# A change to a kernel

A Trainium2 kernel in Tile for eight cores. Each change is traced through the code before it is run; then its result is given, and at the end why.

## The inputs

From the reference program:

~~~python
D_MODEL = 2048
BATCH = 1
SEQ = 512
DEPTH = 2
HEAD_DIM = 128
N_MIX_HEADS = 8
GDN_QK_HEADS = 4
MIX_WIDTH = N_MIX_HEADS * HEAD_DIM
GDN_QK_WIDTH = GDN_QK_HEADS * HEAD_DIM
N_MEM = 256
MEM_HEADS = 4
MEM_WIDTH = MEM_HEADS * HEAD_DIM
CONV_WIDTH = 4
GDN_CHUNK = 64
SB_BLOCK = 128
SB_SUB = 32
PEER_HEADS = 4
PEER_NKEYS = 128
PEER_EXPERTS = PEER_NKEYS * PEER_NKEYS
PEER_QDIM = 256
PEER_HALF = PEER_QDIM // 2
PEER_HALF_TOPK = 16
PEER_TOPK = 8
PEER_BLOCK = 128
N_MIXERS = 2
N_GDN_LAYERS = (DEPTH + 1) // 2
N_SB_LAYERS = DEPTH // 2
DN_ALPHA = (2.0 * DEPTH) ** 0.25
DN_BETA = (8.0 * DEPTH) ** -0.25
LN_EPS = 1e-5
RMS_EPS = 1e-6
GDN_CONV_CH = 2 * GDN_QK_WIDTH + MIX_WIDTH
GDN_IN = 2 * GDN_QK_WIDTH + 2 * MIX_WIDTH + 2 * N_MIX_HEADS + MEM_WIDTH
SB_IN = 3 * MIX_WIDTH + MEM_WIDTH
kernel_name = 'hybrid_gdn_stickbreak_peer_deepnorm'
~~~

The reference program's inputs, by name, type and shape, before any split over the cores:

~~~text
x: bfloat16 [1, 512, 2048]
mem: bfloat16 [1, 256, 2048]
gdn_w_in: bfloat16 [1, 2048, 3600]
gdn_conv: bfloat16 [1, 4, 2048]
gdn_a_log: bfloat16 [1, 8]
gdn_dt_bias: bfloat16 [1, 8]
gdn_onorm: bfloat16 [1, 128]
sb_w_in: bfloat16 [1, 2048, 3584]
mem_w_kv: bfloat16 [2, 2048, 1024]
w_out: bfloat16 [2, 1536, 2048]
ln_mix_g: bfloat16 [2, 2048]
ln_mix_b: bfloat16 [2, 2048]
peer_w_q: bfloat16 [2, 2048, 1024]
peer_keys: bfloat16 [2, 2, 128, 128]
peer_u: bfloat16 [2, 16384, 2048]
peer_v: bfloat16 [2, 16384, 2048]
ln_ffn_g: bfloat16 [2, 2048]
ln_ffn_b: bfloat16 [2, 2048]
~~~

## The kernel

This version passes the check below. Parts that the changes do not touch are left out, as marked.

~~~python
import math
from concourse import mybir
import concourse.bass as bass
from concourse.kernels.custom_comms.mesh import tile_mesh_allgather_device, tile_mesh_alltoall_device
AX = ("core_a", "core_b", "hbm")
ALU = mybir.AluOpType
AF = mybir.ActivationFunctionType
F32 = mybir.dt.float32
BF = mybir.dt.bfloat16
U32 = mybir.dt.uint32
I32 = mybir.dt.int32
P = 128
# ... lines 13 to 18 stand in the diff
        "mem_w_kv": (None, None, AX),
        "mem": (None, AX, None),
        "gdn_a_log": (None, AX),
# ... lines 22 to 25 left out
def kernel(tc, ins, outs):
    nc = tc.nc
    with (
        tc.tile_pool(name="const", bufs=1) as cp,
        tc.tile_pool(name="work", bufs=1) as wp,
        tc.tile_pool(name="psum", bufs=8, space=bass.MemoryType.PSUM) as pp,
    ):
        emit(tc, nc, ins, outs, cp, wp, pp)
def emit(tc, nc, ins, outs, cp, wp, pp):
    X = mybir.AxisListType.X
    nc.scalar.preload_act_table_set("natural_log_exp_and_others")
    def bank(dtype=F32, shape=None):
# ... lines 38 to 44 stand in the diff
    gdn_cm = tc.tile_pool(name="gdn", bufs=1)
    gp = gdn_cm.__enter__()
    ident = cp.tile([P, P], BF, name="ident")
    nc.gpsimd.memset(ident[:], 0.0)
    nc.gpsimd.affine_select(out=ident[:], in_=ident[:], pattern=[[-1, P]], compare_op=ALU.not_equal, fill=1.0, base=0, channel_multiplier=1)
    x_in = ins["x"]
    win = ins["gdn_w_in"]
    w0 = win[0]
    conv = ins["gdn_conv"]
    xt = [slotA([P, 2048]) for _ in range(4)]
    for t in range(4):
        nc.sync.dma_start(out=xt[t][:], in_=x_in[0, t * P:(t + 1) * P, :])
    spid = nc.sync.partition_id()
    sqh = spid // 2
    cw = gp.tile([13, P], BF, name="cw")
    nc.sync.dma_start(out=cw[0:4, :], in_=conv[0, :, bass.ds(sqh * 128, 128)])
    nc.sync.dma_start(out=cw[4:8, :], in_=conv[0, :, bass.ds(sqh * 128 + 512, 128)])
    nc.sync.dma_start(out=cw[8:12, :], in_=conv[0, :, bass.ds(spid * 128 + 1024, 128)])
    wba = gp.tile([P, 16, 32], BF, name="wba")
    nc.vector.memset(wba[:], 0.0)
    nc.scalar.dma_start(out=wba[:, :, 0:16], in_=w0[:, 3072:3088].rearrange("(k p) c -> p k c", p=P))
    nc.scalar.dma_start(out=cw[12:13, :], in_=ins["gdn_onorm"][0:1, :])
    alog = gp.tile([P, 2], BF, name="alog")
    nc.scalar.dma_start(out=alog[:, 0:1], in_=ins["gdn_a_log"][0].partition_broadcast(P))
    nc.scalar.dma_start(out=alog[:, 1:2], in_=ins["gdn_dt_bias"][0].partition_broadcast(P))
    def load_cols(b, src2d, off, ncols):
        nc.sync.dma_start(out=b[:], in_=src2d[:, bass.ds(off, ncols)].rearrange("(k p) c -> p k c", p=P))
        return b
    wk_ = load_cols(slotA([P, 16, 128]), w0, sqh * 128 + 512, 128)
    wq_ = load_cols(slotA([P, 16, 128]), w0, sqh * 128, 128)
    wv_ = load_cols(slotA([P, 16, 128]), w0, spid * 128 + 1024, 128)
    memr = gp.tile([32, 2048], BF, name="Ul")
    nc.scalar.dma_start(out=memr[:], in_=ins["mem"][0, :, :])
    xown = []
# ... lines 79 to 105 stand in the diff
            b = slotB([P, 2, 1024])
            nc.sync.dma_start(out=b[:], in_=ins["peer_w_q"][l, i * 256:(i + 1) * 256, :].rearrange("(k p) c -> p k c", p=P))
            r.append(b)
        return r
    def gconst(name, shape, dtype, pool=cp):
        return pool.tile(shape, dtype, name=name)
# ... lines 112 to 118 left out
    mstr = gconst("mstr", [P, P], BF)
    nc.gpsimd.memset(mstr[:], 0.0)
    nc.gpsimd.affine_select(out=mstr[:], in_=mstr[:], pattern=[[1, P]], compare_op=ALU.is_gt, fill=NEG, base=0, channel_multiplier=-1)
# ... lines 122 to 125 left out
    for n in range(2):
        nc.gpsimd.tensor_copy(id4[:, n, :], ident[:])
# ... lines 128 to 130 left out
    ntri = gconst("ntri", [P, P], BF)
    nc.gpsimd.memset(ntri[:], -1.0)
    nc.gpsimd.affine_select(out=ntri[:], in_=ntri[:], pattern=[[-1, P]], compare_op=ALU.is_ge, fill=0.0, base=0, channel_multiplier=1)
    nones = gconst("nones", [P, P], BF)
    nc.gpsimd.memset(nones[:], -1.0)
    mul01 = gconst("mul01", [P, P], F32)
# ... lines 137 to 140 left out
    epsl = gconst("epsl", [P, 4], F32)
# ... lines 142 to 144 left out
    ppid = nc.tensor.partition_id()
    def evac(i, out, in_):
        if i % 2:
            nc.scalar.copy(out=out, in_=in_)
        else:
            nc.vector.tensor_copy(out, in_)
    man = tc.manual_schedule(engines={mybir.EngineType.PE})
    man.__enter__()
    xT = gp.tile([P, 16, 512], BF, name="xT")
    for t in range(4):
        for g in range(2):
            ps = bank(BF, [P, 8, P])
            for j in range(8):
                nc.tensor.transpose(ps[:, j, :], xt[t][:, (g * 8 + j) * P:(g * 8 + j + 1) * P], ident[:])
            evac(g if t < 3 else 0, xT[:, g * 8:(g + 1) * 8, t * P:(t + 1) * P], ps[:])
    cps = bank(BF, [P, 13])
    nc.tensor.transpose(cps[:], cw[:], ident[0:13, 0:13])
# ... lines 162 to 164 left out
    diag = slotB([P, 12, P])
    for i in [4, 5, 6, 7, 0, 1, 2, 3, 8, 9, 10, 11]:
        nc.gpsimd.tensor_scalar(out=diag[:, i, :], in0=ident[:], scalar1=cwT[:, i:i + 1], scalar2=0.0, op0=ALU.mult, op1=ALU.add)
    mps = bank(BF, [P, 16, 32])
    for j in range(16):
        nc.tensor.transpose(mps[:, j, :], memr[:, bass.DynSlice(j, P, step=16)], ident[0:32, 0:32])
    memTs = gp.tile([P, 16, 32], BF, name="memTs")
    nc.vector.tensor_copy(memTs[:], mps[:])
# ... lines 173 to 181 stand in the diff
            b = slotB([P, 16, P])
# ... lines 183 to 191 stand in the diff
    nc.vector.tensor_tensor(out=hs32[:], in0=hs32[:], in1=ident[:, 96:128], op=ALU.add)
    hs32b = gconst("hs32b", [P, 32], BF)
    nc.vector.tensor_copy(hs32b[:], hs32[:])
    quad = gconst("quad", [P, 4, 32], F32)
    nc.vector.tensor_scalar(out=quad[:], in0=hs32[:].unsqueeze(1).to_broadcast([P, 4, 32]), scalar1=1.0 / 2048, scalar2=None, op0=ALU.mult)
    sel4 = gconst("sel4", [P, 4, 4, 32], BF)
    nc.gpsimd.tensor_copy(sel4[:], ident[:].rearrange("p (q t) -> p q t", q=4).unsqueeze(2).to_broadcast([P, 4, 4, 32]))
# ... lines 199 to 208 left out
    for i in range(4):
        for c in range(4):
            kb = c * 4 + i
            nc.tensor.matmul(ba_ps[c * 32:(c + 1) * 32, :], lhsT=wba[:, kb, :], rhs=xT[:, kb, :], start=(i == 0), stop=(i == 3))
    ba = gp.tile([P, 512], F32, name="KA")
    nc.scalar.copy(out=ba[:], in_=ba_ps[:])
    def proj(w, ps, rng=range(16)):
        for kb in rng:
            nc.tensor.matmul(ps[:], lhsT=w[:, kb, :], rhs=xT[:, kb, :], start=(kb == 0), stop=(kb == 15))
# ... lines 218 to 226 left out
    def padded(ps, i):
        pb = gp.tile([P, 515], BF, name="pb%d" % i)
        nc.gpsimd.memset(pb[:, 0:3], 0.0)
        nc.scalar.copy(out=pb[:, 3:515], in_=ps[:])
# ... lines 231 to 295 left out
        ps = bank()
# ... lines 297 to 306 left out
    r1 = row_bcast(0, mstr)
# ... lines 308 to 313 left out
    nc.vector.tensor_tensor(out=U[:], in0=e1[:], in1=g1[:], op=ALU.mult)
# ... lines 315 to 319 left out
    for l in range(7):
        eng = nc.vector if l < 4 else nc.gpsimd
        eng.tensor_tensor(out=Ul(l), in0=U[:], in1=lmask[:, l:l + 1, :].to_broadcast([P, 4, P]), op=ALU.mult)
    ecol = gp.tile([P, 4, 4], F32, name="ecol")
    nc.gpsimd.tensor_scalar(out=ecol[:, 0, :], in0=spc[:, 4:8], scalar1=-1.0, scalar2=0.0, op0=ALU.mult, op1=ALU.add)
    nc.gpsimd.tensor_copy(ecol[:, 1, :], lc[:, 0:4])
    nc.gpsimd.tensor_tensor(out=ecol[:, 2, :], in0=lc[:, 8:12], in1=gcum, op=ALU.subtract)
    nc.gpsimd.tensor_copy(ecol[:, 3, :], lc[:, 8:12])
    eexp = gp.tile([P, 4, 4], F32, name="eexp")
# ... lines 329 to 340 stand in the diff
            y = bank(F32, [P, 2, P])
            for i in range(2):
                nc.tensor.matmul(y[:, i, :], lhsT=Ul(l)[:, hf * 2 + i, :], rhs=(ident[:] if l == 0 else Pm[hf][:, i, :]), start=True, stop=True)
            z = gp.tile([P, 2, P], BF, name="invz", bufs=4)
            nc.vector.scalar_tensor_tensor(out=z[:], in0=y[:], scalar=-1.0, in1=id4[:], op0=ALU.mult, op1=ALU.add)
            zz.append(z)
        return zz
    def inv_pq(l, zz):
        for hf in range(2):
            z = zz[hf]
            if l == 0:
                Pm[hf] = z
                q0 = gp.tile([P, 2, P], BF, name="invq", bufs=4)
                nc.vector.tensor_tensor(out=q0[:], in0=id4[:], in1=Ul(0)[:, hf * 2:hf * 2 + 2, :], op=ALU.subtract)
                Qm[hf] = q0
                continue
            if l < 6:
# ... lines 358 to 361 left out
                nc.scalar.copy(out=p1[:], in_=pn[:])
# ... lines 363 to 367 left out
            evac(hf, q1[:], qn[:])
            Qm[hf] = q1
    fills = []
    def fill(k=1):
# ... lines 372 to 428 stand in the diff
    env = {}
    def f_sq():
        env["sq"] = silu(cvq)
    def f_qn():
        env["qn"] = normed(env["sq"], 0, SCALE)
# ... lines 434 to 436 left out
    def f_r3():
        env["e2"] = decay(row_bcast(4, minc))
    def f_g2():
        qh_ = env["qn"]
# ... lines 441 to 443 left out
        nc.gpsimd.tensor_tensor(out=eqqg[:, 1], in0=qh_[:], in1=eqqg[:, 0], op=ALU.mult)
        nc.vector.tensor_tensor(out=KA[:, :, 128:256], in0=env["e2"][:], in1=g2[:], op=ALU.mult)
    def f_v(a, b):
        proj(wv_, psv, range(a, b))
    def f_cv():
        pbv = padded(psv, 2)
        env["cvv"] = pbv
    def f_cv2():
        cv = conv(env["cvv"], 2)
        vh = gp.tile([P, 4, P], BF, name="silu2")
        silu(cv, vh[:].rearrange("p a b -> p (a b)"))
        env["vh"] = vh
    zps = bank()
    def f_z(a, b):
        proj(wz_, zps, range(a, b))
    def bc(i):
        return eexp[:, i, :].unsqueeze(2).to_broadcast([P, 4, P])
    def f_tk():
        tk = bank(BF, [P, 4, P])
        for n in range(4):
            nc.tensor.transpose(tk[:, n, :], kh_[:, n, :], ident[:])
        nc.vector.tensor_tensor(out=VK[:, :, 128:256], in0=tk[:], in1=bc(1), op=ALU.mult)
        nc.vector.tensor_tensor(out=KA[:, :, 0:128], in0=tk[:], in1=bc(2), op=ALU.mult)
    def f_tv():
        tv = bank(BF, [P, 4, P])
        for n in range(4):
            nc.tensor.transpose(tv[:, n, :], env["vh"][:, n, :], ident[:])
        nc.vector.tensor_tensor(out=VK[:, :, 0:128], in0=tv[:], in1=bc(0), op=ALU.mult)
    kvmine = gp.tile([P, 2, 256], BF, name="kvmine")
    kvps = {}
    def f_kv(l, c):
        if c == 0:
            kvps[l] = bank(F32, [P, 256])
        ps = kvps[l]
        for kb in range(c * 8, c * 8 + 8):
# ... lines 479 to 495 stand in the diff
        [lambda: f_kv(0, 0)],
        [f_cv2, f_qn],
        [lambda: f_kv(0, 1), f_tk],
# ... lines 499 to 503 left out
        [lambda: f_z(6, 10), lambda: next(ma)],
# ... lines 505 to 513 left out
    silu(zps, z2[:])
    uw = gp.tile([P, 4, 256], BF, name="uw")
    for hf in range(2):
        ps = bank(F32, [P, 2, 256])
        for i in range(2):
            nc.tensor.matmul(ps[:, i, :], lhsT=Qm[hf][:, i, :], rhs=VK[:, hf * 2 + i, :], start=True, stop=True)
        for i in range(2):
            evac(i, uw[:, hf * 2 + i, :], ps[:, i, :])
    GT = gp.tile([P, 4, P], BF, name="pb2")
    AT = gp.tile([P, 4, P], BF, name="silu2")
    ops = bank(F32, [P, 4, P])
    S = [None] * 4
    bps = bank(F32, [P, 3, P])
    xps = {}
    def mk_x(n):
        ps = bank(F32, [P, 256])
        nc.tensor.matmul(ps[:], lhsT=uw[:, n, 128:256], rhs=KA[:, n, :], start=True, stop=True)
        if n < 3:
            nc.vector.scalar_tensor_tensor(out=AT[:, n, :], in0=ident[:], scalar=eexp[:, 3, n:n + 1], in1=ps[:, 0:128], op0=ALU.mult, op1=ALU.subtract)
        nc.vector.tensor_tensor(out=GT[:, n, :], in0=eqqg[:, 1, n, :], in1=ps[:, 128:256], op=ALU.subtract)
    def mk_s(n):
        nc.tensor.matmul(bps[:, n, :], lhsT=KA[:, n, 0:128], rhs=uw[:, n, 0:128], start=True, stop=(n == 0))
        if n > 0:
            nc.tensor.matmul(bps[:, n, :], lhsT=AT[:, n, :], rhs=S[n][:], start=False, stop=True)
        s_ = gp.tile([P, P], BF, name="state", bufs=3)
        nc.scalar.copy(out=s_[:], in_=bps[:, n, :])
        S[n + 1] = s_
    def mk_o(n):
        nc.tensor.matmul(ops[:, n, :], lhsT=uw[:, n, 0:128], rhs=KA[:, n, 128:256], start=True, stop=(n == 0))
        if n > 0:
            nc.tensor.matmul(ops[:, n, :], lhsT=S[n][:], rhs=GT[:, n, :], start=False, stop=True)
# ... lines 545 to 548 left out
    mk_s(1)
    mk_x(3)
    mk_o(1)
# ... lines 552 to 558 stand in the diff
    ofl = ops[:].rearrange("p a b -> p (a b)")
    nc.scalar.activation(osq[:], ofl, AF.Square)
    sps = bank()
    nc.tensor.matmul(sps[:], lhsT=onesb[:], rhs=osq[:], start=True, stop=True)
    ot = gp.tile([P, 512], F32, name="th", bufs=3)
    nc.vector.scalar_tensor_tensor(out=ot[:], in0=z2[:], scalar=onh, in1=ofl, op0=ALU.mult, op1=ALU.mult)
# ... lines 565 to 588 stand in the diff
        return d
# ... lines 590 to 596 stand in the diff
            r.append(t)
        return r
# ... lines 599 to 605 stand in the diff
        nc.scalar.activation(scr[:], r[:], AF.Square, accum_out=m2[:, 1:2])
        yield
        ps = bank(F32, [P, 2])
        nc.tensor.matmul(ps[:], lhsT=quadm, rhs=m2[:], start=True, stop=True)
        mm = wp.tile([P, 2], F32, name="lnmm", bufs=2)
        nc.vector.tensor_copy(mm[:], ps[:])
        var = wp.tile([P, 1], F32, name="lnvar", bufs=2)
        nc.vector.scalar_tensor_tensor(out=var[:], in0=mm[:, 0:1], scalar=mm[:, 0:1], in1=mm[:, 1:2], op0=ALU.mult, op1=ALU.subtract)
        nc.vector.tensor_scalar(out=var[:], in0=var[:], scalar1=-1.0, scalar2=1.0e-5, op0=ALU.mult, op1=ALU.add)
        rs = wp.tile([P, 1], F32, name="lnrs", bufs=2)
        nc.gpsimd.tensor_tensor(out=rs[:], in0=var[:], in1=epsl[:, 2:3], op=ALU.pow)
        nc.vector.scalar_tensor_tensor(out=r[:], in0=r[:], scalar=mm[:, 0:1], in1=g[:], op0=ALU.subtract, op1=ALU.mult)
        yield
        xo = wp.tile([P, 512], BF, name="xres", bufs=4)
        nc.vector.scalar_tensor_tensor(out=xo[:], in0=r[:], scalar=rs[:], in1=b[:], op0=ALU.mult, op1=ALU.add)
        res.append(xo)
    def warm(n):
# ... lines 623 to 636 stand in the diff
            q, j = kb // 4, kb % 4
            for h in range(4):
                nc.tensor.matmul(qp[h * 32:(h + 1) * 32, :], lhsT=xTo[:, j, q, :], rhs=wpq[kb // 2][:, kb % 2, h * 256:(h + 1) * 256], start=(kb == 0), stop=(kb == 15))
        yield
        qs = wp.tile([P, 2, P], BF, name="pq", bufs=2)
        nc.vector.tensor_copy(qs[:].rearrange("p a b -> p (a b)"), qp[:])
        tp = bank(BF, [P, 2, P])
        for j in range(2):
            nc.tensor.transpose(tp[:, j, :], qs[:, j, :], ident[:])
        yield
        qT = wp.tile([P, 2, P], BF, name="pqT", bufs=2)
        nc.vector.tensor_copy(qT[:], tp[:])
# ... lines 649 to 651 left out
        yield
# ... lines 653 to 677 left out
        nc.vector.tensor_tensor(out=oh4, in0=oh4, in1=sif[:].unsqueeze(2).to_broadcast([P, 2, 8, 8]), op=ALU.mult)
        e2 = wp.tile([P, 2, 8], F32, name="e2s", bufs=2)
        nc.vector.tensor_reduce(out=e2[:].rearrange("p a b -> p (a b)"), in_=oh[:], axis=X, op=ALU.add)
        ef = wp.tile([P, 8], F32, name="ef", bufs=2)
# ... lines 682 to 688 stand in the diff
            nc.scalar.copy(out=xd[:, q, :], in_=ps[:])
        nmx = wp.tile([P, 1], F32, name="nmx", bufs=2)
        nc.vector.tensor_scalar(out=nmx[:], in0=cv[:, 0:1], scalar1=-1.0, scalar2=None, op0=ALU.mult)
        ge = wp.tile([P, 8], F32, name="ge", bufs=2)
        gs = wp.tile([P, 1], F32, name="gs", bufs=2)
        nc.scalar.activation(ge[:], cv[:], AF.Exp, bias=nmx[:], accum_out=gs[:])
# ... lines 695 to 704 stand in the diff
    def peer_dots(us, xd, hd):
        xdf = xd[:].rearrange("p a b -> p (a b)")
        for s in range(8):
            j1 = wp.tile([P, 2048], BF, name="junk", bufs=2)
            if s % 4 == 2:
                nc.vector.tensor_tensor_reduce(out=j1[:], in0=us[s][:], in1=xdf, scale=1.0, scalar=0.0, op0=ALU.mult, op1=ALU.add, accum_out=hd[:, s:s + 1])
            else:
                nc.vector.tensor_tensor(out=j1[:], in0=us[s][:], in1=xdf, op=ALU.mult)
                nc.scalar.activation(j1[:], j1[:], AF.Identity, accum_out=hd[:, s:s + 1])
            yield
    def peer_act(hd, ge):
        act = wp.tile([P, 8], F32, name="pact", bufs=2)
        nc.scalar.activation(act[:], hd[:], AF.Gelu)
        nc.vector.tensor_tensor(out=act[:], in0=act[:], in1=ge[:], op=ALU.mult)
        dg = wp.tile([P, 8, 32], BF, name="dg", bufs=2)
        nc.vector.tensor_tensor(out=dg[:], in0=hs32b[:].unsqueeze(1).to_broadcast([P, 8, 32]), in1=act[:].unsqueeze(2).to_broadcast([P, 8, 32]), op=ALU.mult)
        return dg
    def peer_sum(dg, vs):
        po = bank()
        for s in range(8):
# ... lines 725 to 750 stand in the diff
    ET = mybir.EngineType
    ALL = {ET.PE, ET.DVE, ET.Activation, ET.Pool}
    def run(gen, fills=()):
# ... lines 754 to 858 stand in the diff
            nc.vector.tensor_tensor(out=a[:], in0=zps[j][:, 0:N[j]], in1=a[:], op=ALU.max)
# ... lines 860 to 908 stand in the diff
~~~

## The check

Each version is built for the chip and then run in the instruction-level simulator with its race detector on. The run must end, and the outputs must be finite and agree with the reference within bounds. A version can fail by a data race, a semaphore race, a deadlock, NaN or inf, wrong values, a read of memory that it has not written, or a refusal by the build. The simulator fills memory that was never written with NaN and refuses most reads of bytes that still belong to an earlier tile. Tile gives a tile its slot at its first write; tiles of one tag take their slots in the order in which the code first writes them, while other ready work may be reordered; a deadlock over slots is found when the kernel is built.

## Change 1, to the kernel above

~~~diff
--- before.py
+++ after.py
@@ -13,6 +13,7 @@
 RG = [list(range(8))]
 ALPHA = 4.0 ** 0.25
 NEG = -1.0e30
+NSA, NSG = 11, 3
 SCALE = 128.0 ** -0.5
 def input_shard_spec():
     return {
@@ -38,7 +39,7 @@
         n = 512 if dtype == F32 else 1024
         return pp.tile(shape or [P, n], dtype, name="bank")
     def slotA(shape, dtype=BF):
-        return wp.tile(shape, dtype, name="sa", bufs=12)
+        return wp.tile(shape, dtype, name="sa", bufs=NSA)
     def slotB(shape, dtype=BF):
         return wp.tile(shape, dtype, name="sb", bufs=8)
     probe0 = cp.tile([1, 32], BF, name="probe0")
@@ -79,27 +80,15 @@
     for H in range(2):
         b = wp.tile([P, 512], BF, name="xres", bufs=4)
         for q in range(4):
-            nc.sync.dma_start(out=b[q * 32:(q + 1) * 32, :], in_=x_in[0, bass.ds(spid * 64 + H * 32, 32), q * 512:(q + 1) * 512])
+            nc.sync.dma_start(out=b[q * 32:(q + 1) * 32, :], in_=x_in[0, bass.ds(spid * 32 + H * 256, 32), q * 512:(q + 1) * 512])
         xown.append(b)
     lnp = cp.tile([32, 512], BF, name="lnp")
     for i, nm in enumerate(["ln_mix_g", "ln_mix_b", "ln_ffn_g", "ln_ffn_b"]):
         nc.sync.dma_start(out=lnp[i * 8:(i + 1) * 8, :], in_=ins[nm][:, :].rearrange("l (h f) -> (l h) f", h=4))
     keys = gp.tile([P, 2, 2, P], BF, name="keys")
     nc.sync.dma_start(out=keys[:], in_=ins["peer_keys"][:, :, :, :].rearrange("l p n c -> n l p c"))
-    def load_wqm(src, off, mk):
-        r = []
-        for i in range(4):
-            b = mk(i)
-            nc.sync.dma_start(out=b[:], in_=src[i * 512:(i + 1) * 512, off:off + 512].rearrange("(k p) c -> p k c", p=P))
-            r.append(b)
-        return r
-    def load_wout(l, rng):
-        r = []
-        for i in rng:
-            b = slotA([P, 2048])
-            nc.sync.dma_start(out=b[:], in_=ins["w_out"][l, i * P:(i + 1) * P, :])
-            r.append(b)
-        return r
+    def load_wout(l, b):
+        return load_cols(b, ins["w_out"][l], spid * 256, 256)
     def load_wpq(l, rng):
         r = []
         for i in rng:
@@ -173,9 +162,7 @@
     memT = gp.tile([P, 8, 16, 32], BF, name="memT")
     tile_mesh_allgather_device(tc, memT[:].rearrange("p r k m -> p r (k m)"), memTs[:].rearrange("p k m -> p (k m)"), "R p f -> S p R f", replica_groups=RG)
     gpid = nc.gpsimd.partition_id()
-    xo64 = slotB([P, 16, 64])
-    nc.gpsimd.tensor_copy(xo64[:], xT[:, :, bass.ds(gpid * 64, 64)])
-    pr0 = nc.sync.dma_start(out=probe0[:], in_=xo64[0:1, 0, 0:32])
+    pr0 = nc.sync.dma_start(out=probe0[:], in_=xT[0:1, 15, 480:512])
     with tc.issue_after(pr0.ins):
         wkv = []
         for l in range(2):
@@ -183,9 +170,9 @@
             nc.sync.dma_start(out=b[:], in_=ins["mem_w_kv"][l].rearrange("(p k) c -> p k c", p=P))
             wkv.append(b)
         wz_ = load_cols(slotA([P, 16, 128]), w0, spid * 128 + 2048, 128)
-        wqm0 = load_wqm(w0, 3088, lambda i: slotB([P, 4, 512]))
-        wout0 = load_wout(0, range(12))
-        wpq0 = load_wpq(0, range(3))
+        wqm0 = load_cols(slotA([P, 16, P]), w0, sqh * 128 + 3088, 128)
+        wout0 = load_wout(0, wp.tile([P, 12, 256], BF, name="wout0"))
+        wpq0 = load_wpq(0, range(5))
     hs32 = gconst("hs32", [P, 32], F32)
     nc.vector.tensor_tensor(out=hs32[:], in0=ident[:, 0:32], in1=ident[:, 32:64], op=ALU.add)
     nc.vector.tensor_tensor(out=hs32[:], in0=hs32[:], in1=ident[:, 64:96], op=ALU.add)
@@ -329,12 +316,6 @@
     nc.scalar.activation(eexp[:], ecol[:], AF.Exp)
     Pm = [None, None]
     Qm = [None, None]
-    def qm_mm(ps, lhs, wqm, rng):
-        for kb in rng:
-            for c in range(2):
-                for H in range(2):
-                    o = c * 64 + H * 32
-                    nc.tensor.matmul(ps[o:o + 32, :], lhsT=lhs(H, kb), rhs=wqm[kb // 4][:, kb % 4, c * 256:(c + 1) * 256], start=(kb == 0), stop=(kb == 15))
     def inv_y(l):
         zz = []
         for hf in range(2):
@@ -372,57 +353,49 @@
         for _ in range(k):
             if fills:
                 fills.pop(0)()
-    def mem_attention(ps, l, res):
-        qm = wp.tile([P, 256], BF, name="qm", bufs=1)
-        nc.scalar.copy(out=qm[:], in_=ps[:])
-        tp = bank(BF, [P, 2, P])
-        for j in range(2):
-            nc.tensor.transpose(tp[:, j, :], qm[:, j * P:(j + 1) * P], ident[:])
-        qmT = wp.tile([P, 2, P], BF, name="qmT", bufs=1)
-        nc.scalar.copy(out=qmT[:], in_=tp[:])
-        yield
-        sp = bank(F32, [P, 2, 256])
-        for j in range(2):
-            for hh in range(2):
-                nc.tensor.matmul(sp[hh * 64:(hh + 1) * 64, j, :], lhsT=qmT[:, j, hh * 64:(hh + 1) * 64], rhs=kvall[:, hh * 2 + j, l, :], start=True, stop=True)
-        mx = wp.tile([P, 2], F32, name="mmx", bufs=1)
+    kmv = cp.tile([P, 2, 2, 256], BF, name="kmv")
+    vmem = cp.tile([P, 2, 2, P], BF, name="vmem")
+    def mem_attention(ps, l, dst):
+        nh = len(dst)
+        qmT = wp.tile([P, nh, P], BF, name="qmT", bufs=1)
+        nc.scalar.copy(out=qmT[:], in_=ps[:])
+        yield
+        sp = bank(F32, [P, nh, 256])
+        for j in range(nh):
+            nc.tensor.matmul(sp[:, j, :], lhsT=qmT[:, j, :], rhs=kmv[:, 0, l, :], start=True, stop=True)
+        mx = wp.tile([P, nh], F32, name="mmx", bufs=1)
         nc.vector.tensor_reduce(out=mx[:], in_=sp[:], axis=X, op=ALU.max)
         nc.vector.tensor_scalar(out=mx[:], in0=mx[:], scalar1=-SCALE, scalar2=None, op0=ALU.mult)
         yield
-        pe = wp.tile([P, 2, 256], F32, name="mpe", bufs=1)
-        sm = wp.tile([P, 2], F32, name="msm", bufs=1)
-        for j in range(2):
+        pe = wp.tile([P, nh, 256], F32, name="mpe", bufs=1)
+        sm = wp.tile([P, nh], F32, name="msm", bufs=1)
+        for j in range(nh):
             nc.scalar.activation(pe[:, j, :], sp[:, j, :], AF.Exp, bias=mx[:, j:j + 1], scale=SCALE, accum_out=sm[:, j:j + 1])
         yield
         nc.vector.reciprocal(sm[:], sm[:])
-        pb = wp.tile([P, 2, 256], BF, name="mpb", bufs=1)
-        for j in range(2):
+        pb = wp.tile([P, nh, 256], BF, name="mpb", bufs=1)
+        for j in range(nh):
             nc.vector.tensor_scalar(out=pb[:, j, :], in0=pe[:, j, :], scalar1=sm[:, j:j + 1], scalar2=None, op0=ALU.mult)
         yield
-        tq = bank(BF, [P, 2, 2, P])
+        tq = bank(BF, [P, 2, nh, P])
         for mt in range(2):
-            for j in range(2):
+            for j in range(nh):
                 nc.tensor.transpose(tq[:, mt, j, :], pb[:, j, mt * P:(mt + 1) * P], ident[:])
-        pT = wp.tile([P, 2, 2, P], BF, name="mpT", bufs=1)
+        pT = wp.tile([P, 2, nh, P], BF, name="mpT", bufs=1)
         nc.scalar.copy(out=pT[:], in_=tq[:])
         yield
-        op = bank(F32, [P, 4, 64])
-        for h in range(4):
-            hh, j = h // 2, h % 2
+        op = bank(F32, [P, nh, P])
+        for mt in range(2):
+            nc.tensor.matmul(op[:], lhsT=vmem[:, l, mt, :], rhs=pT[:, mt], start=(mt == 0), stop=(mt == 1))
+        for j in range(nh):
+            nc.vector.tensor_copy(dst[j][:, 256:384], op[:, j, :])
+        yield
+    def f_vmem():
+        ps = bank(BF, [P, 2, 2, P])
+        for l in range(2):
             for mt in range(2):
-                nc.tensor.matmul(op[:, h, :], lhsT=vmem[:, l, mt, h, :], rhs=pT[:, mt, j, hh * 64:(hh + 1) * 64], start=(mt == 0), stop=(mt == 1))
-        om = wp.tile([P, 4, 64], BF, name="om", bufs=1)
-        nc.vector.tensor_copy(om[:], op[:])
-        res.append(om)
-        yield
-    kvall = cp.tile([P, 8, 2, 256], BF, name="kvall")
-    vmem = cp.tile([P, 2, 2, 4, P], BF, name="vmem")
-    def f_vmem(l):
-        ps = bank(BF, [P, 2, 4, P])
-        for mt in range(2):
-            for h in range(4):
-                nc.tensor.transpose(ps[:, mt, h, :], kvall[:, 4 + h, l, mt * P:(mt + 1) * P], ident[:])
-        evac(l, vmem[:, l], ps[:])
+                nc.tensor.transpose(ps[:, l, mt, :], kmv[:, 1, l, mt * P:(mt + 1) * P], ident[:])
+        nc.scalar.copy(out=vmem[:], in_=ps[:])
     eqqg = gp.tile([P, 2, 4, P], F32, name="eqqg")
     KA = gp.tile([P, 4, 256], BF, name="KA")
     VK = gp.tile([P, 4, 256], BF, name="VK")
@@ -479,17 +452,22 @@
             nc.tensor.matmul(ps[:], lhsT=wkv[l][:, kb, :], rhs=memT[:, :, kb, :], start=(kb == 0), stop=(kb == 15))
         if c == 1:
             evac(1, kvmine[:, l, :], ps[:])
-    qmp = bank(F32, [P, 256])
+    qmp = bank(F32, [P, 2, P])
+    xT4 = xT[:].rearrange("p k (h s) -> p k h s", h=2)
+    ptp = (ppid % 2) * 128
     def f_qm(a, b):
-        qm_mm(qmp, lambda H, kb: xo64[:, kb, H * 32:(H + 1) * 32], wqm0, range(a, b))
+        for kb in range(a, b):
+            nc.tensor.matmul(qmp[:], lhsT=wqm0[:, kb, :], rhs=xT4[:, kb, :, bass.ds(ptp, 128)], start=(kb == 0), stop=(kb == 15))
+    comb0 = [wp.tile([P, 384], BF, name="comb", bufs=2) for _ in range(2)]
     z2 = gp.tile([P, 512], F32, name="z2")
     zz = inv_y(0)
     inv_pq(0, zz)
     proj(wv_, psv, range(9, 12))
-    om0 = []
-    ma = mem_attention(qmp, 0, om0)
+    ma = mem_attention(qmp, 0, comb0)
     def f_ag():
+        kvall = gp.tile([P, 8, 2, 256], BF, name="memT")
         tile_mesh_allgather_device(tc, kvall[:], kvmine[:], "R p l m -> S p R l m", replica_groups=RG)
+        nc.gpsimd.tensor_copy(kmv[:].rearrange("p v l m -> p v (l m)"), kvall[:].rearrange("p (v h) l m -> p v h (l m)", v=2)[:, :, bass.ds(gpid // 2, 1), :].squeeze(2))
     plan = [
         [lambda: f_v(12, 16), f_sq],
         [f_cv, f_r3],
@@ -552,7 +530,7 @@
     mk_s(2)
     mk_o(2)
     mk_o(3)
-    f_vmem(0)
+    f_vmem()
     next(ma)
     next(ma)
     osq = gp.tile([P, 512], BF, name="pb0")
@@ -565,24 +543,24 @@
     rst = gp.tile([P, 512], F32, name="th", bufs=3)
     nc.scalar.activation(rst[:], sps[:], AF.Ln, bias=epsl[:, 1:2], scale=1.0 / 128)
     nc.scalar.activation(rst[:], rst[:], AF.Exp, scale=-0.5)
-    oT = wp.tile([P, 8, 64], BF, name="oT", bufs=1)
-    nc.vector.tensor_tensor(out=oT[:].rearrange("p a b -> p (a b)"), in0=ot[:], in1=rst[:], op=ALU.mult)
     next(ma)
     next(ma)
     next(ma)
-    om = om0[0]
-    f_vmem(1)
+    for H in range(2):
+        nc.vector.tensor_tensor(out=comb0[H][:, 0:256], in0=ot[:, H * 256:(H + 1) * 256], in1=rst[:, H * 256:(H + 1) * 256], op=ALU.mult)
+    wpq0 += load_wpq(0, range(5, 8))
     man.__exit__(None, None, None)
     keyT = cp.tile([P, 2, 2, P], BF, name="keyT")
     kps = bank(BF, [P, 4, P])
     for i in range(4):
         nc.tensor.transpose(kps[:, i, :], keys[:, i // 2, i % 2, :], ident[:])
     nc.vector.tensor_copy(keyT[:].rearrange("c l p n -> c (l p) n"), kps[:])
+    st = {"n": 0}
     def own_transpose(src):
         ps = bank(BF, [P, 4, P])
         for j in range(4):
             nc.tensor.transpose(ps[:, j, :], src[:, j * P:(j + 1) * P], ident[:])
-        d = wp.tile([P, 4, 4, 32], BF, name="xTo", bufs=4)
+        d = st["lp"].tile([P, 4, 4, 32], BF, name="xTo", bufs=4)
         dv = d[:].rearrange("p j q t -> p j (q t)")
         nc.scalar.copy(out=dv[:, 0:2, :], in_=ps[:, 0:2, :])
         nc.vector.tensor_copy(dv[:, 2:4, :], ps[:, 2:4, :])
@@ -590,7 +568,7 @@
     def ln_params(i, l):
         r = []
         for w in (i, i + 1):
-            t = wp.tile([P, 512], BF, name="lnp%d" % (w % 2), bufs=2)
+            t = st["lp"].tile([P, 512], BF, name="lnp%d" % (w % 2), bufs=2)
             ps = bank()
             nc.tensor.matmul(ps[:], lhsT=selh[:, w * 2 + l].rearrange("p a b -> p (a b)"), rhs=lnp[:], start=True, stop=True)
             nc.scalar.copy(out=t[:], in_=ps[:])
@@ -599,7 +577,7 @@
     quadm = quad[:].rearrange("p a b -> p (a b)")
     def layernorm(xres, y, gb, res):
         g, b = gb
-        r = wp.tile([P, 512], F32, name="lnr_", bufs=1)
+        r = st["lp"].tile([P, 512], F32, name="lnr_", bufs=1)
         m2 = wp.tile([P, 2], F32, name="lnm2", bufs=2)
         nc.vector.scalar_tensor_tensor(out=r[:], in0=xres[:], scalar=ALPHA, in1=y[:], op0=ALU.mult, op1=ALU.add, accum_out=m2[:, 0:1])
         scr = bank()
@@ -623,14 +601,29 @@
         ps = bank()
         for i in range(n):
             nc.tensor.matmul(ps[:], lhsT=ident[:], rhs=sel4[:].rearrange("p a b c -> p (a b c)"), start=True, stop=True)
-    def out_proj(ps, oall, om, w, H, a, b):
-        for kb in (list(range(8, 12)) + list(range(8)))[a:b]:
-            l = (om[:, kb - 8, :] if kb >= 8 else oall[:, kb, :])[:, H * 32:(H + 1) * 32]
+    def out_proj(comb, w):
+        call = wp.tile([P, 8, 384], BF, name="call", bufs=2)
+        tile_mesh_allgather_device(tc, call[:], comb[:], "R p f -> S p R f", replica_groups=RG)
+        yield
+        yT = wp.tile([P, 8, 2, 32], BF, name="yT", bufs=2)
+        for cb in range(2):
+            ps = bank(F32, [P, 8, 32])
+            for kb in range(12):
+                rhs = call[:, kb, 0:256] if kb < 8 else call[:, 2 * (kb - 8):2 * (kb - 8) + 2, 256:384]
+                nc.tensor.matmul(ps[:].rearrange("p a b -> p (a b)"), lhsT=w[:, kb, cb * P:(cb + 1) * P], rhs=rhs, start=(kb == 0), stop=(kb == 11))
+            evac(cb + 1, yT[:, :, cb, :], ps[:])
+        yr = wp.tile([P, 8, 64], BF, name="yr", bufs=2)
+        tile_mesh_alltoall_device(tc, yr[:], yT[:].rearrange("p r c t -> p r (c t)"), replica_groups=RG)
+        yield
+        ys = bank()
+        for j in range(4):
             for q in range(4):
-                nc.tensor.matmul(ps[q * 32:(q + 1) * 32, :], lhsT=l, rhs=w[kb][:, q * 512:(q + 1) * 512], start=(kb == 8), stop=(kb == 7))
+                kb = q * 4 + j
+                nc.tensor.matmul(ys[q * 32:(q + 1) * 32, j * P:(j + 1) * P], lhsT=yr[:, kb // 2, (kb % 2) * 32:(kb % 2) * 32 + 32], rhs=ident[:], start=True, stop=True)
+        yield ys
     u_rows = ins["peer_u"][:, :, :].rearrange("l e d -> (l e) d")
     v_rows = ins["peer_v"][:, :, :].rearrange("l e d -> (l e) d")
-    def peer_route(xo, wpq, l, st, res):
+    def peer_route(xo, wpq, l, res):
         xTo = own_transpose(xo)
         qp = bank(F32, [P, 256])
         for kb in range(16):
@@ -682,7 +675,7 @@
         nc.vector.tensor_scalar(out=ef[:], in0=e2[:, 0, :], scalar1=128.0, scalar2=float(l * 16384), op0=ALU.mult, op1=ALU.add)
         idx = wp.tile([P, 8], U32, name="idx", bufs=2)
         nc.vector.tensor_tensor(out=idx[:], in0=ef[:], in1=e2[:, 1, :], op=ALU.add)
-        xd = st["lp"].tile([P, 4, 512], BF, name="xa", bufs=2)
+        xd = st["lp"].tile([P, 4, 512], BF, name="xd", bufs=2)
         for q in range(4):
             ps = bank()
             nc.tensor.matmul(ps[:], lhsT=sel4[:, q].rearrange("p a b -> p (a b)"), rhs=xo[:], start=True, stop=True)
@@ -695,10 +688,15 @@
         nc.vector.reciprocal(gs[:], gs[:])
         nc.vector.tensor_scalar(out=ge[:], in0=ge[:], scalar1=gs[:], scalar2=None, op0=ALU.mult)
         res.append((idx, ge, xd))
-    def gather(rows, idx, rng, slot):
+    def slotG():
+        st["n"] += 1
+        if st["n"] % (NSA + NSG) < NSA:
+            return slotA([P, 2048])
+        return st["lp"].tile([P, 2048], BF, name="sg", bufs=NSG)
+    def gather(rows, idx, rng):
         vs = []
         for s in rng:
-            v = slot([P, 2048])
+            v = slotG()
             nc.gpsimd.indirect_dma_start(v[:], None, rows, bass.IndirectOffsetOnAxis(ap=idx[:, s:s + 1], axis=0))
             vs.append(v)
         return vs
@@ -725,26 +723,21 @@
             for q in range(4):
                 nc.tensor.matmul(po[q * 32:(q + 1) * 32, :], lhsT=dg[:, s, :], rhs=vs[s][:, q * 512:(q + 1) * 512], start=(s == 0), stop=(s == 7))
         return po
-    oall = wp.tile([P, 8, 64], BF, name="oall", bufs=1)
-    tile_mesh_alltoall_device(tc, oall[:], oT[:], replica_groups=RG)
-    pr1 = nc.sync.dma_start(out=probe0[:], in_=oT[0:1, 0, 0:32])
-    with tc.issue_after(pr1.ins):
-        wpq0 += load_wpq(0, range(3, 8))
     gdn_cm.__exit__(None, None, None)
     with tc.tile_pool(name="late", bufs=1, reuse_waits="tile") as lp:
+        st["lp"] = lp
         layers(tc, nc, ins, outs, dict(locals()))
 def layers(tc, nc, ins, outs, env):
-    (lp, wp, bank, slotA, slotB, oall, om, wout0, wpq0, xown, ident, mstr, ntri, nones, mul01, epsl,
-     load_cols, load_wqm, load_wout, load_wpq, spid, out_proj, ln_params, layernorm, own_transpose,
-     peer_route, gather, u_rows, v_rows, peer_act, peer_sum, mem_attention, qm_mm, peer_dots, warm) = [env[k] for k in (
-        "lp wp bank slotA slotB oall om wout0 wpq0 xown ident mstr ntri nones mul01 epsl "
-        "load_cols load_wqm load_wout load_wpq spid out_proj ln_params layernorm own_transpose "
-        "peer_route gather u_rows v_rows peer_act peer_sum mem_attention qm_mm peer_dots warm").split()]
-    st = {"lp": lp}
+    (lp, wp, bank, ppid, spid, comb0, wout0, wpq0, xown, ident, mstr, ntri, nones, epsl,
+     load_cols, load_wout, load_wpq, out_proj, ln_params, layernorm, own_transpose,
+     peer_route, gather, u_rows, v_rows, peer_act, peer_sum, mem_attention, peer_dots, warm) = [env[k] for k in (
+        "lp wp bank ppid spid comb0 wout0 wpq0 xown ident mstr ntri nones epsl "
+        "load_cols load_wout load_wpq out_proj ln_params layernorm own_transpose "
+        "peer_route gather u_rows v_rows peer_act peer_sum mem_attention peer_dots warm").split()]
     w1 = ins["sb_w_in"][0]
-    with tc.issue_after(env["pr1"].ins):
-        wsb = [load_cols(lp.tile([P, 16, 128], BF, name="wsb%d" % i), w1, spid * 128 + 1024 * i, 128) for i in range(3)]
-        wqm1 = load_wqm(w1, 3072, lambda i: lp.tile([P, 4, 512], BF, name="wqm1%d" % i))
+    wsb = [load_cols(lp.tile([P, 16, 128], BF, name="wsb%d" % i), w1, spid * 128 + 1024 * i, 128) for i in range(3)]
+    wqm1 = load_cols(lp.tile([P, 16, 128], BF, name="wqm1"), w1, (spid // 2) * 128 + 3072, 128)
+    wout1 = load_wout(1, lp.tile([P, 12, 256], BF, name="wout1"))
     probe = lp.tile([1, 64], BF, name="probe")
     def gate(src):
         return tc.issue_after(nc.sync.dma_start(out=probe[:, 0:32], in_=src).ins)
@@ -754,105 +747,49 @@
         for _ in gen:
             if fills:
                 next(fills, None)
-    def mix_and_peer(xr, oall, om, wout, wpq, l, each):
-        with tc.manual_schedule(engines=ALL):
-            ys = [bank(), bank()]
-            out_proj(ys[0], oall, om, wout, 0, 0, 12)
-            gb = ln_params(0, l)
-            out_proj(ys[1], oall, om, wout, 1, 0, 5)
-            xs, rt = [], []
-            hda = wp.tile([P, 8], F32, name="hd", bufs=2)
-            hdb = wp.tile([P, 8], F32, name="hd", bufs=2)
-            g = layernorm(xr[0], ys[0], gb, xs)
-            next(g)
-            next(g)
-            out_proj(ys[1], oall, om, wout, 1, 5, 12)
-            warm(2)
-            run(g)
-            run(peer_route(xs[0], wpq, l, st, rt))
-            gb2 = ln_params(2, l)
-            idx, ge, xd = rt[0]
-            ua = gather(u_rows, idx, range(3), slotA)
-            run(layernorm(xr[1], ys[1], gb, xs))
-            ua += gather(u_rows, idx, range(3, 8), slotA)
-            va = gather(v_rows, idx, range(4), slotA)
-            da = peer_dots(ua, xd, hda)
-            run(peer_route(xs[1], wpq, l, st, rt), da)
-            nc.scalar.preload_act_table_set("gelu_and_others")
-            idxb, geb, xdb = rt[1]
-            va += gather(v_rows, idx, range(4, 8), slotB)
-            ub = gather(u_rows, idxb, range(8), slotA)
-            run(da)
-            dg = peer_act(hda, ge)
-            vb = gather(v_rows, idxb, range(2), slotB)
-            db = peer_dots(ub, xdb, hdb)
-            x2a = []
-            po = peer_sum(dg, va)
-            run(layernorm(xs[0], po, gb2, x2a), db)
-            each(0, x2a[0])
-            vb += gather(v_rows, idxb, range(2, 8), slotB)
-            run(db)
-            dg = peer_act(hdb, geb)
-            nc.scalar.preload_act_table_set("natural_log_exp_and_others")
-            each(2, None)
-            po = peer_sum(dg, vb)
-            x2b = []
-            run(layernorm(xs[1], po, gb2, x2b))
-            each(1, x2b[0])
-            each(3, vb[7])
-    x2, xTo, xas, pqkv, wout1, wpq1 = [], [], [], [], [], []
-    def proj1(H, which=(0, 1, 2)):
-        if H == 0:
-            pqkv.extend(bank(F32, [P, 8, 2, 32]) for _ in range(3))
-        for i in which:
-            for kb in range(16):
-                q, j = kb // 4, kb % 4
-                nc.tensor.matmul(pqkv[i][:, :, H, :], lhsT=wsb[i][:, kb, :], rhs=xas[H][:, :, j, q, :], start=(kb == 0), stop=(kb == 15))
-    om1 = []
-    def share(step, x):
-        if step < 2:
-            x2.append(x)
-            t = own_transpose(x)
-            xTo.append(t)
-            xa = lp.tile([P, 8, 4, 4, 32], BF, name="xa", bufs=2)
-            tile_mesh_allgather_device(tc, xa[:].rearrange("p r j q t -> p r (j q t)"), t[:].rearrange("p j q t -> p (j q t)"), "R p f -> S p R f", replica_groups=RG)
-            xas.append(xa)
-        elif step == 2:
-            proj1(0)
-        else:
-            with gate(x[0:1, 0:32]):
-                wout1.extend(load_wout(1, range(3)))
-            with gate(xTo[1][0:1, 0, 0, :]):
-                wout1.extend(load_wout(1, range(3, 12)))
-                wpq1.extend(load_wpq(1, range(3)))
-            qmp = bank(F32, [P, 256])
-            qm_mm(qmp, lambda H, kb: xTo[H][:, kb % 4, kb // 4, :], wqm1, range(16))
-            ma = mem_attention(qmp, 1, om1)
-            next(ma)
-            warm(4)
-            proj1(1, (0, 1))
-            stick_breaking(ma)
-    def stick_breaking(ma):
-        qT1 = lp.tile([P, 512], BF, name="qT1")
-        kT1 = lp.tile([P, 512], BF, name="kT1")
-        vT1 = lp.tile([P, 512], BF, name="vT1")
-        fl = [p[:].rearrange("p r h t -> p (r h t)") for p in pqkv]
-        nc.scalar.activation(qT1[:], fl[0], AF.Copy, scale=SCALE)
-        nc.vector.tensor_copy(kT1[:, 256:512], fl[1][:, 256:512])
-        nc.scalar.copy(out=kT1[:, 0:256], in_=fl[1][:, 0:256])
-        N = [512 - 128 * j for j in range(4)]
-        J = [3, 2, 1, 0]
+    ptp = (ppid % 2) * 4
+    qT1 = lp.tile([P, 512], BF, name="qT1")
+    kT1 = lp.tile([P, 512], BF, name="kT1")
+    v1 = lp.tile([P, 4, P], BF, name="v1")
+    ov = outs[0][0, :, :].rearrange("(h r t) f -> t r h f", h=2, t=32)
+    def gather_x(x):
+        t = own_transpose(x)
+        xa = lp.tile([P, 8, 4, 4, 32], BF, name="xa", bufs=1)
+        tile_mesh_allgather_device(tc, xa[:].rearrange("p r j q t -> p r (j q t)"), t[:].rearrange("p j q t -> p (j q t)"), "R p f -> S p R f", replica_groups=RG)
+        return xa
+    def proj1(H, xa, w):
+        ps = bank(F32, [P, 8, 32])
+        for kb in range(16):
+            nc.tensor.matmul(ps[:], lhsT=w[:, kb, :], rhs=xa[:, :, kb % 4, kb // 4, :], start=(kb == 0), stop=(kb == 15))
+        return ps[:].rearrange("p r t -> p (r t)")
+    def mixer1(H, xa, comb):
+        c0 = H * 256
+        pk = proj1(H, xa, wsb[1])
+        nc.vector.tensor_copy(kT1[:, c0:c0 + 256], pk)
+        pq = proj1(H, xa, wsb[0])
+        nc.scalar.activation(qT1[:, c0:c0 + 256], pq, AF.Copy, scale=SCALE)
+        yield
+        pv = proj1(H, xa, wsb[2])
+        vT1 = lp.tile([P, 256], BF, name="vT1")
+        J = [1, 0] if H == 0 else [3, 2, 1, 0]
+        lo = {j: max(j * P, c0) for j in J}
+        N = {j: c0 + 256 - lo[j] for j in J}
         zps, aa, shi, slo, att = {}, {}, {}, {}, {}
         for j in J:
             zps[j] = bank()
-            nc.tensor.matmul(zps[j][:, 0:N[j]], lhsT=kT1[:, j * P:(j + 1) * P], rhs=qT1[:, j * P:512], start=True, stop=True)
-            nc.tensor.matmul(zps[j][:, 0:128], lhsT=ident[:], rhs=mstr[:], start=False, stop=False, skip_group_check=True)
+            diag = j * P >= c0
+            nc.tensor.matmul(zps[j][:, 0:N[j]], lhsT=kT1[:, j * P:(j + 1) * P], rhs=qT1[:, lo[j]:c0 + 256], start=True, stop=True)
+            if diag:
+                nc.tensor.matmul(zps[j][:, 0:128], lhsT=ident[:], rhs=mstr[:], start=False, stop=False, skip_group_check=True)
         for j in J:
             aa[j] = lp.tile([P, N[j]], F32, name="sba%d" % j)
             nc.vector.tensor_scalar(out=aa[j][:], in0=zps[j][:, 0:N[j]], scalar1=40.0, scalar2=None, op0=ALU.min)
             nc.scalar.activation(aa[j][:], aa[j][:], AF.Exp)
-        next(ma)
-        proj1(1, (2,))
+        nc.scalar.copy(out=vT1[:], in_=pv)
+        pm = bank(F32, [P, 4, 32])
+        for kb in range(16):
+            nc.tensor.matmul(pm[:], lhsT=wqm1[:, kb, :], rhs=xa[:, bass.ds(ptp, 4), kb % 4, kb // 4, :], start=(kb == 0), stop=(kb == 15))
+        yield
         for j in J:
             a = aa[j]
             nc.scalar.activation(a[:], a[:], AF.Ln, bias=epsl[:, 3:4])
@@ -860,49 +797,132 @@
             shi[j] = lp.tile([P, N[j]], BF, name="shi%d" % j)
             slo[j] = lp.tile([P, N[j]], BF, name="slo%d" % j)
             nc.vector.tensor_copy(shi[j][:], a[:])
-            eng = nc.gpsimd if j in (1, 2) else nc.vector
-            eng.tensor_tensor(out=slo[j][:], in0=a[:], in1=shi[j][:], op=ALU.subtract)
+            nc.vector.tensor_tensor(out=slo[j][:], in0=a[:], in1=shi[j][:], op=ALU.subtract)
+        ma = mem_attention(pm, 1, [comb])
         next(ma)
-        nc.vector.tensor_copy(vT1[:], fl[2])
-        vtp = bank(BF, [P, 4, P])
-        v1 = lp.tile([P, 4, P], BF, name="v1")
+        vtp = bank(BF, [P, 2, P])
+        for i in range(2):
+            nc.tensor.transpose(vtp[:, i, :], vT1[:, i * P:(i + 1) * P], ident[:])
+        next(ma)
+        yield
         for j in J:
             z = zps[j]
-            for jj in range(3, j, -1):
-                o = (jj - j) * 128
+            for jj in J:
+                if jj <= j:
+                    break
+                o = lo[jj] - lo[j]
                 for part in (shi, slo):
                     nc.tensor.matmul(z[:, o:N[j]], lhsT=nones[:], rhs=part[jj][:], start=False, stop=False, skip_group_check=True)
             nc.tensor.matmul(z[:, 0:N[j]], lhsT=ntri[:], rhs=shi[j][:], start=False, stop=False, skip_group_check=True)
             nc.tensor.matmul(z[:, 0:N[j]], lhsT=ntri[:], rhs=slo[j][:], start=False, stop=True, skip_group_check=True)
             att[j] = lp.tile([P, N[j]], BF, name="att%d" % j)
             nc.scalar.activation(att[j][:], z[:, 0:N[j]], AF.Exp)
-        for j in range(4):
-            nc.tensor.transpose(vtp[:, j, :], vT1[:, j * P:(j + 1) * P], ident[:])
-        nc.vector.tensor_copy(v1[:], vtp[:])
-        next(ma)
-        ops = bank()
-        for j in range(4):
-            nc.tensor.matmul(ops[:, 128 * j:512], lhsT=v1[:, j, :], rhs=att[j][:], start=(j == 0), stop=(j == 3))
-        oT = wp.tile([P, 8, 64], BF, name="oT", bufs=1)
-        ofl = oT[:].rearrange("p a b -> p (a b)")
-        nc.vector.tensor_copy(ofl[:, 0:256], ops[:, 0:256])
-        nc.scalar.copy(out=ofl[:, 256:512], in_=ops[:, 256:512])
+        nc.vector.tensor_copy(v1[:, 2 * H:2 * H + 2, :], vtp[:])
         next(ma)
         next(ma)
-        st["oT"] = oT
-    mix_and_peer(xown, oall, om, wout0, wpq0, 0, share)
-    oall1 = wp.tile([P, 8, 64], BF, name="oall", bufs=1)
-    tile_mesh_alltoall_device(tc, oall1[:], st["oT"][:], replica_groups=RG)
-    with gate(st["oT"][0:1, 0, 0:32]):
-        wpq1 += load_wpq(1, range(3, 8))
-    ov = outs[0][0, :, :].rearrange("(r h t) f -> t r h f", h=2, t=32)
-    def finish(step, x):
-        if step >= 2:
-            return
+        yield
+        next(ma)
+        ops = bank(F32, [P, 256])
+        for j in reversed(J):
+            nc.tensor.matmul(ops[:, lo[j] - c0:256], lhsT=v1[:, j, :], rhs=att[j][:], start=(j == 0), stop=(j == J[0]))
+        nc.scalar.copy(out=comb[:, 0:256], in_=ops[:])
+        next(ma)
+        yield
+    def finish(x, H):
         for c in range(2):
-            fin = lp.tile([P, 8, 256], BF, name="fin", bufs=2)
+            fin = wp.tile([P, 8, 256], BF, name="sa", bufs=NSA)
             tile_mesh_allgather_device(tc, fin[:], x[:, c * 256:(c + 1) * 256], "R p f -> S p R f", replica_groups=RG)
             for q in range(4):
                 f0 = q * 512 + c * 256
-                nc.sync.dma_start(out=ov[:, :, step, f0:f0 + 256], in_=fin[q * 32:(q + 1) * 32, :, :])
-    mix_and_peer(x2, oall1, om1[0], wout1, wpq1, 1, finish)
+                nc.sync.dma_start(out=ov[:, :, H, f0:f0 + 256], in_=fin[q * 32:(q + 1) * 32, :, :])
+    def hd():
+        return wp.tile([P, 8], F32, name="hd", bufs=2)
+    GELU, EXP = "gelu_and_others", "natural_log_exp_and_others"
+    with tc.manual_schedule(engines=ALL):
+        oA, oB = out_proj(comb0[0], wout0), out_proj(comb0[1], wout0)
+        next(oA)
+        next(oB)
+        next(oA)
+        gb = ln_params(0, 0)
+        next(oB)
+        yA = next(oA)
+        xs, rt, x2, ts = [], [], [], []
+        run(layernorm(xown[0], yA, gb, xs))
+        yB = next(oB)
+        run(peer_route(xs[0], wpq0, 0, rt))
+        gb2 = ln_params(2, 0)
+        idx, ge, xd = rt[0]
+        ua = gather(u_rows, idx, range(3))
+        run(layernorm(xown[1], yB, gb, xs))
+        ua += gather(u_rows, idx, range(3, 8))
+        va = gather(v_rows, idx, range(4))
+        hda, hdb = hd(), hd()
+        da = peer_dots(ua, xd, hda)
+        run(peer_route(xs[1], wpq0, 0, rt), da)
+        idxb, geb, xdb = rt[1]
+        nc.scalar.preload_act_table_set(GELU)
+        va += gather(v_rows, idx, range(4, 8))
+        run(da)
+        dg = peer_act(hda, ge)
+        nc.scalar.preload_act_table_set(EXP)
+        ub = gather(u_rows, idxb, range(5))
+        db = peer_dots(ub, xdb, hdb)
+        po = peer_sum(dg, va)
+        run(layernorm(xs[0], po, gb2, x2), db)
+        xa = gather_x(x2[0])
+        next(db, None)
+        ub += gather(u_rows, idxb, range(5, 8))
+        vb = gather(v_rows, idxb, range(4))
+        comb1 = [wp.tile([P, 384], BF, name="comb", bufs=2) for _ in range(2)]
+        run(mixer1(0, xa, comb1[0]), db)
+        oA = out_proj(comb1[0], wout1)
+        next(oA)
+        vb += gather(v_rows, idxb, range(4, 8))
+        run(db)
+        nc.scalar.preload_act_table_set(GELU)
+        dg = peer_act(hdb, geb)
+        nc.scalar.preload_act_table_set(EXP)
+        with gate(vb[7][0:1, 0:32]):
+            wpq1 = load_wpq(1, range(8))
+        next(oA)
+        po = peer_sum(dg, vb)
+        gb1 = ln_params(0, 1)
+        run(layernorm(xs[1], po, gb2, x2))
+        xa = gather_x(x2[1])
+        yA = next(oA)
+        xs1, rt = [], []
+        run(layernorm(x2[0], yA, gb1, xs1))
+        run(peer_route(xs1[0], wpq1, 1, rt))
+        gb2 = ln_params(2, 1)
+        idx, ge, xd = rt[0]
+        ua = gather(u_rows, idx, range(8))
+        va = gather(v_rows, idx, range(4))
+        hda, hdb = hd(), hd()
+        da = peer_dots(ua, xd, hda)
+        run(mixer1(1, xa, comb1[1]), da)
+        oB = out_proj(comb1[1], wout1)
+        next(oB)
+        va += gather(v_rows, idx, range(4, 8))
+        run(da)
+        nc.scalar.preload_act_table_set(GELU)
+        dg = peer_act(hda, ge)
+        nc.scalar.preload_act_table_set(EXP)
+        next(oB)
+        yB = next(oB)
+        run(layernorm(x2[1], yB, gb1, xs1))
+        run(peer_route(xs1[1], wpq1, 1, rt))
+        idxb, geb, xdb = rt[1]
+        ub = gather(u_rows, idxb, range(6))
+        po = peer_sum(dg, va)
+        nc.scalar.preload_act_table_set(GELU)
+        x3 = []
+        db = peer_dots(ub, xdb, hdb)
+        run(layernorm(xs1[0], po, gb2, x3), db)
+        ub += gather(u_rows, idxb, range(6, 8))
+        vb = gather(v_rows, idxb, range(8))
+        finish(x3[0], 0)
+        run(db)
+        dg = peer_act(hdb, geb)
+        po = peer_sum(dg, vb)
+        run(layernorm(xs1[1], po, gb2, x3))
+        finish(x3[1], 1)
~~~

### Trace

1. Hunks in order.
- Constants: `NSA, NSG = 11, 3`; tag `sa` goes from 12 to 11 slots.
- `xown` rows become `spid * 32 + H * 256`; `load_wqm` goes; `load_wout` becomes a column load.
- `xo64` goes; `pr0` reads `xT`; `wqm0`, `wout0` and five `wpq0` tiles are loaded.
- `mem_attention` is rewritten with `kmv`, `vmem`, `comb`; `kvall` moves to `gp` tag `memT`.
- `f_qm`, `f_ag`, `f_vmem` change; `comb0` replaces `oT`; `xTo`, `lnp*`, `lnr_` move to the late pool.
- `out_proj` becomes allgather, column matmul, alltoall, transpose.
- `slotG` spreads gathers over `sa` and `sg`; `layers` is rewritten with `mixer1(H, ...)`, `finish`, and a linear schedule.

2. Token map. Core r owns tokens H·256 + r·32 + t. `ov` is `"(h r t) f -> t r h f"`, h=2, t=32, so r=8 and the token is h·256 + r·32 + t. `finish` writes `ov[:, :, H, ...]`, 32×8×256, from `fin[q*32:(q+1)*32, :, :]`, the same shape. The maps agree.

3. Memory head, layer 0. `wqm0` holds columns `sqh * 128 + 3088`, head r//2. `xT4[:, kb, :, bass.ds(ptp, 128)]` is [P,2,128], with `ptp` 0 or 128: half the tokens of each 256. `qmp` is [P,2,P], 1 KiB in one bank, start at kb 0 and stop at kb 15. The `f_qm` ranges in the plan are left out.

4. Who writes `kmv`? `f_ag` gathers `kvmine` to `kvall` [P,8,2,256], 8192 B, equal to `memT` [P,8,16,32]. It takes that single slot once the `f_kv` reads are done; f_ag needs `kvmine`, hence those same matmuls, so no cycle. Does a peer's write land on a `memT` still being read? The helper's body is unseen; Tile states that a collective has ready signals its peers wait for. The copy views the eight ranks as (v=2, h=4) and picks `gpid // 2`: [P,2,512] on both sides, SBUF to SBUF, legal on GpSimd. `vmem` is written by `f_vmem()` before the remaining steps of `ma`, whose last reads it.

5. `mem_attention` has six yields, as the old one had. After the plan, the printed code steps two and three times; with `next(ma)` in the plan that is six. In `mixer1` the calls count 1+1+2+1+1 = 6. `sp` is [P,nh,256] F32, at most 2 KiB. Its two matmuls set start on separate columns; the Trainium skill's PSUM page says the flag clears bits, not data, and neither group accumulates further.

6. Operand shapes: `nc.scalar.copy(out=qmT[:], in_=ps[:])` in layer 1 has `qmT` [P,1,128] and `pm` [P,4,32]. The element order and the count, 128, agree, so values are right. Will the builder accept different dims? Other elementwise lines, such as `qs[:].rearrange("p a b -> p (a b)")`, flatten first, while matmuls mix [P,256] with [P,8,32]. No printed line decides; this stays an open risk of refusal.

7. `out_proj`. `call[:, kb, 0:256]` is mixer head kb; for kb 8..11 ranks 2(kb-8) and the next give two 128-token pieces, [P,2,128], matching step 3. `yT` holds feature cb·128+p of the core's 256 and tokens rank by rank. After the alltoall, `yr[:, kb // 2, (kb % 2) * 32 ...]` is feature block kb = 4q+j, written to `ys[q*32.., j*P..]`: block kb·128 = q·512 + j·128. kb=0 gives source 0, c=0; kb=7 gives source 3, c=1, q=1, j=3; kb=15 gives source 7, c=1, q=3, j=3. Each is a single start/stop matmul. Both `comb0` halves are written: 0:256 by the product, 256:384 by `mem_attention`.

8. Generator steps. oA in layer 0: next, next, `yA = next(oA)`, three yields; oB, and both in layer 1, likewise. `db` starts with five `ub` tiles: layernorm yields twice, then `next(db, None)`, so s=0,1,2 are done before `ub += gather(...)`, which extends the same list. No index past the end.

9. Stick-breaking. H=0: J=[1,0], lo {1:128, 0:0}, N {128, 256}. H=1: lo {3:384, 2:256, 1:256, 0:256}, N {128,256,256,256}. The term from jj has width N[j] - (lo[jj]-lo[j]) = N[jj]. For j=0, jj=3: o=128, width 128. Blocks 0 and 1 under H=1 lie before the queries, so the mask is skipped by `if diag`. Their bits are set by the first matmul, so the later start=False ones add. `ops` starts at j=0, which covers all 256 columns. `kT1` and `v1` keep half 0 from the first mixer.

10. PSUM banks under H=1: four `zps`, then `pm` or `sp`, `vtp`, and one more; pv goes at the `vT1` copy. `tq` comes after `sp` is read. At most seven of eight.

11. `sa`/`sg` trips, n modulo 14, A below 11. Layer 0: `ua` n=1..8 A; `va` 9,10 A, 11..13 sg, 14..16 A. The eleventh A is n=14; 15 and 16 need two `ua` released, and `da` was stepped through `peer_route`'s several yields. `ub` 17..21: five plus five `va` in A, ten. `vb` 25..27 sg follow `peer_sum(dg, va)`.

12. Layer 1. `ua` 33..38 A, 39,40 sg; `va` 41 sg, 42..48 A, with `da` stepped five times in the mixer. `ub` 49..52 A brings 7+4 = 11; 53,54 sg plus `va[0]` fill three. These sit before `peer_sum` and fit exactly. Then 55 sg, 56 A, `vb` 57..64 A: live are ub2, ub3, ub7 and eight `vb`, eleven.

13. `finish(x3[0], 0)` now wants two more `sa` slots, before `run(db)` reads ub2 and ub3. Does that close a cycle? The dots run on VectorE and ScalarE, and need only gathers issued earlier and `xd`. Unless the unprinted allgather puts a waiting instruction on VectorE or ScalarE, they go on and free slots. No printed line makes a cycle.

14. Other tags. `xres` 4: `x2[0]` replaces `xown[0]`, `xs1[0]` replaces `xs[0]`, `x3[0]` replaces `x2[0]`, each after its last layernorm read. `lnp0/1` 2: `gb1` takes `gb`, the last takes layer 0's `gb2`, both read earlier. `sb` 8: diag, two `wkv`, five `wpq0`; the last three take diag and `wkv`. `wpq1` follows both routes of `wpq0`. `comb` second pair follows the first's allgathers.

15. Space. In the GDN phase the const and work pools change by −4096 (`sa`) +6144 +12288 +4096 +1536 −3072 −6144 (`kvall`) −3072 (`vmem`) −10240 (moved) = −2560 B. Late adds 10240 −16384 +4096 +6144 +12288 −4352 −8192 = +3840, so that phase ends 1280 B higher. The total cannot be formed, as peer temporaries and consts are left out.

16. Values: `yT` rounds the projection once to bf16 before the layernorm. That is small beside a finite bound, though top-k choice is sensitive.

17. Weighing. No race, unwritten read or certain cycle was found. The riskiest new access is `kvall` in the `memT` slot, closed by the dependence of `kvmine` on the last `memT` read and by the collective's ready signals. What remains is the shape of the `qmT` copy, the 1280 B, and the `fin` slots; none is shown to fail. The forecast is a pass.

Verdict before the run: it passes the check (chance of passing: 70 in 100).

### Result

The version passed the check.

## Why change 1 passed

A near version read memory that it had not written, or went out of bounds:

~~~text
concourse.bass_interp.WorkerFailure: Worker process crashed during simulation: 1 (exit code 1), 2 (exit code 1), 3 (exit code 1), 4 (exit code 1), 5 (exit code 1), 6 (exit code 1), 7 (exit code 1)
Worker 1 raised RuntimeError: Attempt to read data for sbuf tensor comb_562 (id: 87) accessed memory that's partially uninitialized
(The other workers' errors are in this exception's `raised`, and on stderr.)
~~~

From that version to this one:

~~~diff
--- before.py
+++ after.py
@@ -546,4 +546,5 @@
     next(ma)
     next(ma)
+    next(ma)
     for H in range(2):
         nc.vector.tensor_tensor(out=comb0[H][:, 0:256], in0=ot[:, H * 256:(H + 1) * 256], in1=rst[:, H * 256:(H + 1) * 256], op=ALU.mult)
~~~

The easiest break is in the right third of the two `comb0` tiles. The product loop fills `comb0[H][:, 0:256]`. Columns 256 to 383 are written only by `nc.vector.tensor_copy(dst[j][:, 256:384], op[:, j, :])`, in the last segment of `mem_attention`, before its sixth `yield`. A Python generator emits nothing past the last `yield` reached, so six `next(ma)` calls are needed. The printed code has one in the plan, two after `f_vmem()`, and three before the product loop; the left-out plan lines must hold no other, as a seventh call would raise `StopIteration`.

The near version has two where this one has three. Five calls stop after `pT`, so the copy is never emitted. The first segment of `out_proj` then sends all of `comb[:]` through `tile_mesh_allgather_device`. The message, "sbuf tensor comb_562 ... partially uninitialized", fits: 256 of 384 columns written. The tile is one of `comb0`, because the line that differs advances only the generator that writes those two tiles. The reader is that allgather, the only printed read of them; the message itself names neither line. The added `next(ma)` emits the copies for both tiles.

The rule comes from the code's generator and the message's refusal of unwritten bytes. The pass also shows that no slot cycle, race or refusal arises on the simulated run. No run on a chip is shown.

The trace in hindsight. The forecast was right. Step 5 decides it, by counting six yields against two, three and one calls, with step 7, which names the writers of 0:256 and 256:384. Neither says that a missing call leaves those columns unwritten, and step 17 ranks `kvall` as riskier. Step 5 rests on left-out plan lines, step 4 on the unseen collective body, step 13 on the unseen allgather. The byte sums of step 15 recount to −2560, +3840 and 1280.

The result settles, for build and simulator, the `[P,1,128]` from `[P,4,32]` copy of step 6, the `fin` slots of step 13, and the 1280 B of step 15.

To carry over. When a generator emits a tile's last write and the consumer now sends the whole tile, count the `next` calls against the `yield` that follows that write, and check that every column of the tile has a writer before the send.
